# Two-layer fp32 network: retention heads, gated linear recurrence, merge, feed-forward

A Trainium2 kernel in raw Bass, and a series of changes to it. Each change is traced through the code, then its result is given.

Each of two layers runs four retention heads, a gated linear recurrence in two channel groups, a merge and a feed-forward part over 520 tokens held in SBUF. Each product with the weights is built from F32R high and low parts, and PE accumulates it in one of the two slots of `PP`, each slot two PSUM banks. PE counts finished tiles in `p_done`; `t_free` counts the tiles that have been read, and `tile_begin` for tile idx waits until tile idx - 2 is freed. Apart from the weights' high and low parts, which GpSimd makes, the activation engine (ACT) makes the high parts, the table functions and the state DMAs, while DVE makes the low parts, the convolution, the scan and the sums. Scratch buffers `FA`, `R` and `DEC` are reused by phase, and counting semaphores scaled by layer and head order the handovers.

## The inputs

The reference program's inputs, by name, type and shape:

~~~text
x_prompt: float32 [1, 512, 1024]
x_sample: float32 [8, 1, 1024]
state_ret: float32 [2, 8, 4, 256, 512]
state_lru: float32 [2, 8, 1280]
state_conv: float32 [2, 8, 3, 1280]
w_in: float32 [2, 1024, 10752]
norm_mix: float32 [2, 1024]
gn_gain: float32 [2, 2048]
w_ret_out: float32 [2, 2048, 1024]
conv_w: float32 [2, 4, 1280]
conv_b: float32 [2, 1280]
lru_wa: float32 [2, 16, 80, 80]
lru_ba: float32 [2, 1280]
lru_wx: float32 [2, 16, 80, 80]
lru_bx: float32 [2, 1280]
lru_lambda: float32 [2, 1280]
w_lru_out: float32 [2, 1280, 1024]
b_gate: float32 [2, 2, 1024]
w_o: float32 [2, 1024, 1024]
norm_ffn: float32 [2, 1024]
w_gate_up: float32 [2, 1024, 5632]
w_down: float32 [2, 2816, 1024]
norm_final: float32 [1024]
~~~

## The kernel

This version passes the check below. Parts that the changes do not touch are left out, as marked.

~~~python
from contextlib import ExitStack
import concourse.bass as bass
from concourse import mybir
F32 = mybir.dt.float32
F32R = mybir.dt.float32r
ACT = mybir.ActivationFunctionType
ALU = mybir.AluOpType
AX = mybir.AxisListType
P = 128
DEPTH, DM, SEQ, NS = 2, 1024, 512, 8
TOK = SEQ + NS
HALF = TOK // 2
MT = DM // P
HEADS, DK, DV = 4, 256, 512
KT, VT = DK // P, DV // P
TT = SEQ // P
LW, CW, NBLK = 1280, 4, 16
LT = LW // P
GROUPS = 2
GT = LT // GROUPS
DFF = 2816
FH = 2
FT = DFF // P // FH
EPS = 1e-6
UW = 8 * P
BLK = LW // NBLK
BAND = [sorted({(b * BLK + e) // P for b in range(t * P // BLK, (t * P + P - 1) // BLK + 1)
                for e in (0, BLK - 1)}) for t in range(GT)]
QK, GATES = 2 * KT, VT
YG_UNIT = [(MT + 2 * len(BAND[t])) // 2 for t in range(GT)]
MG_UNIT = (2 * MT + GT) // 3
LRU_GATES = [n for t in range(GT) for n in (YG_UNIT[t],) * 2]
assert MG_UNIT * 3 == 2 * MT + GT
K_DOWN = (6, FT - 6)
U_HEAD = QK + VT + GATES + MT // 2
RUNS = ([(HEADS * U_HEAD, (MT,))]
        + [(1, (MT,) * GT + tuple(LRU_GATES) + (MT,) * GT), (MT, (GT,)), (1, tuple(LRU_GATES)),
           (MT, (MG_UNIT,) * 3), (MT, (MT,))] + [(2 * FT, (MT,)), (MT, K_DOWN)] * FH)
B_LRU = HEADS * U_HEAD
X_EARLY = 2
B_X = [[B_LRU + t - (MT // 2 if t < X_EARLY else 0) for t in range(GT)],
       [B_LRU + 3 * GT + t for t in range(GT)]]
B_Y = [B_LRU + GT, B_LRU + 4 * GT + MT]
B_OUT = B_LRU + 4 * GT
B_MERGE = B_LRU + 6 * GT + MT
B_WO = B_MERGE + 3 * MT
B_FFN = B_WO + MT
U_FFN = 2 * FT + 2 * MT
UNITS = B_FFN + FH * U_FFN
assert UNITS == sum(n * len(w) for n, w in RUNS)
T_HEAD = QK + VT + GATES + 2 + MT
C_LRU = HEADS * T_HEAD
C_X = [[C_LRU + t - (MT if t < X_EARLY else 0) for t in range(GT)],
       [C_LRU + 4 * GT + t for t in range(GT)]]
C_Y = [C_LRU + GT, C_LRU + 5 * GT + MT]
C_OUT = C_LRU + 5 * GT
C_MERGE = C_LRU + 8 * GT + MT
C_WO = C_MERGE + 3 * MT
C_FFN = C_WO + MT
T_FFN = 2 * FT + MT
TILES = C_FFN + FH * T_FFN
TILE0 = 2
TG = [0, 1, 4, 2]
T_MEAN, T_VAR = 3, 5
UG = [0, 1, 3, 2]
assert UNITS % 2 == TILES % 2 == U_HEAD % 2 == T_HEAD % 2 == C_MERGE % 2 == B_MERGE % 2 == MT // 2 % 2 == 0
N_SC, N_TK, N_VS, N_TV, N_AT, N_ST = 0, 4, 6, 7, 11, 15
AUX_USES = 17
BANK = [0, 1, 2, 3, 0, 1, 2, 3, 0, 1, 2, 0, 1, 2, 0, 1, 2]
BANK_SO = 3
PREV = [max([m for m in range(n) if BANK[m] == BANK[n]], default=None) for n in range(AUX_USES)]
ST_OFF = [sum(SEQ - P * i for i in range(j)) for j in range(TT + 1)]
SRING, VRING = 4, 2
SUSES = [len(range(r, NS, SRING)) for r in range(SRING)]
PC_GN, PC_CW, PC_CB, PC_BA, PC_BX, PC_BG, PC_SP = 0, 16, 56, 66, 76, 86, 102
PCOLS = 112
def build(nc, wstream, xt, params, norms, tables, dec, kdt, slru, sconv, sret, ident,
          yt, ret_p, ret_s, lru_o, conv_p, conv_s, vscr):
    ctx = ExitStack()
    with ctx:
        def sb(name, shape, dt=F32):
            return ctx.enter_context(nc.sbuf_tensor(name, shape, dt))
        def sem(name):
            return ctx.enter_context(nc.semaphore(name))
        X = sb("residual", [P, MT, TOK])
        XH = sb("x_high", [P, MT, TOK], F32R)
        XL = sb("x_low", [P, MT, TOK], F32R)
        WR = sb("w_raw", [P, 2, UW])
        WH = sb("w_high", [P, 2, UW], F32R)
        WL = sb("w_low", [P, 2, UW], F32R)
        ACC = sb("ret_acc", [P, MT, TOK])
        COS = sb("cos_r", [P, TOK])
        SIN = sb("sin_r", [P, TOK])
        DEC = sb("decay", [P, SEQ])
        RINV = sb("rinv", [P, TOK])
        ONES = sb("ones", [P, P])
        ID = sb("ident_sb", [P, P])
        PAR = sb("params_all", [P, DEPTH, PCOLS])
        CUR = sb("params_cur", [P, PCOLS])
        NRM = sb("norms_all", [P, 2 * DEPTH + 1, MT])
        GAIN = sb("gain_cur", [P, MT])
        GAIN2 = GAIN[:, :].rearrange("p (n two) -> p two n", two=2)
        KDT = sb("kd_all", [P, HEADS, TT + 1])
        KDC = sb("kd_cur", [P, TT + 1])
        GNC = sb("gn_cur", [P, VT])
        SLR = sb("state_lru_sb", [P, LT, NS])
        SCV = sb("state_conv_sb", [P, LT, CW - 1, NS])
        LRO = sb("lru_out_sb", [P, LT, NS + 1])
        CVP = sb("conv_p_sb", [P, LT, CW - 1])
        CVS = sb("conv_s_sb", [P, LT, CW - 1, NS])
        EPST2 = sb("eps", [P, 2])
        EPST, TOUCH = EPST2[:, 0:1], EPST2[:, 1:2]
        KSC = sb("k_sample", [P, KT, NS])
        R_HEAD = 4 * KT * TOK + 2 * TT * DV + 2 * TT * DK + 2 * ST_OFF[TT]
        R = sb("split_scratch", [P, max(R_HEAD, 2 * FT * TOK, (2 * MT - 1) * TOK + 2 * GT * TOK)], F32R)
        def rview(off, a, b):
            return R[:, off:off + a * b].rearrange("p (a b) -> p a b", a=a)
        QH, QL, KH, KL = (rview(i * KT * TOK, KT, TOK) for i in range(4))
        o = 4 * KT * TOK
        VH, VL = rview(o, TT, DV), rview(o + TT * DV, TT, DV)
        OGH, OGL = rview(o, VT, TOK), rview(o + VT * TOK, VT, TOK)
        o += 2 * VT * TOK
        KDH, KDL = rview(o, TT, DK), rview(o + TT * DK, TT, DK)
        o += 2 * TT * DK
        STH, STL = R[:, o:o + ST_OFF[TT]], R[:, o + ST_OFF[TT]:o + 2 * ST_OFF[TT]]
        XCH, XCL = (rview(i * GT * TOK, GT, TOK) for i in range(2))
        GLH, GLL = (rview((2 * MT - 1 + i * GT) * TOK, GT, TOK) for i in range(2))
        MH, ML = rview(0, MT, TOK), rview(MT * TOK, MT, TOK)
        AH, AL = rview(0, FT, TOK), rview(FT * TOK, FT, TOK)
        sizes = [("qk", 2 * KT * TOK), ("vo", VT * TOK), ("sg", VT * TOK), ("rt", 2 * TOK),
                 ("s", 3 * KT * DV), ("t", KT * DV), ("vb", VRING * DV), ("s3", KT * DV), ("sum", TOK)]
        FA = sb("scratch", [P, sum(n for _, n in sizes)])
        at, pos = {}, 0
        for name, n in sizes:
            at[name] = pos
            pos += n
        def fview(off, a, b):
            return FA[:, off:off + a * b].rearrange("p (a b) -> p a b", a=a)
        QF, KF = fview(at["qk"], KT, TOK), fview(at["qk"] + KT * TOK, KT, TOK)
        SQ4 = fview(at["t"], VT, TOK)
        VF = OF = fview(at["vo"], VT, TOK)
        SG = fview(at["sg"], VT, TOK)
        STF = FA[:, at["sg"]:at["sg"] + ST_OFF[TT]]
        RT = fview(at["rt"], 2, TOK)
        SF = fview(at["rt"], KT, DV)
        SS = [fview(at["s"] + r * KT * DV, KT, DV) for r in range(3)] + [fview(at["s3"], KT, DV)]
        TS = [fview(at["t"], KT, DV), fview(at["rt"], KT, DV)]
        VB = fview(at["vb"], VRING, DV)
        VS = FA[0:NS, at["t"]:at["t"] + DV]
        SUM = RSTD = FA[:, at["sum"]:at["sum"] + TOK]
        SSQ = FA[:, at["s3"]:at["s3"] + TOK]
        SQT = fview(at["rt"], 2, TOK)
        e_, z_, z2, acc = (DEC[:, LT * i:LT * (i + 1)] for i in range(4))
        ACCL = fview(0, MT, TOK)
        o = MT * TOK
        XCF = fview(o, GT, TOK)
        o += GT * TOK
        LA, IX, YF, AF = (fview(o + 2 * i * TOK, 2, TOK) for i in range(4))
        o += 8 * TOK
        DF, HF, XR = (FA[:, o + i * TOK:o + (i + 1) * TOK] for i in range(3))
        assert o + 3 * TOK <= pos
        ZM = fview(MT * TOK, 4, TOK)
        MG = FA[:, (MT + 4) * TOK:(MT + 5) * TOK]
        BG = CUR[:, PC_BG:PC_BG + 2 * MT].rearrange("p (w n two) -> p w two n", w=2, two=2)
        FG = fview(0, 2, TOK)
        FF = FA[:, 2 * TOK:3 * TOK]
        PP = ctx.enter_context(nc.psum_tensor("proj", [P, 2, 2, 512], F32))
        AUX = ctx.enter_context(nc.psum_tensor("aux", [P, 4, 512], F32))
        names = ("go_pool go_pe setup_ld boot w_split w_used p_done t_free "
                 "rope_done qk_high qk_low st_high st_low aux_mm aux_free kv_high kv_low "
                 "vs_st dec_ld trig_ld silu_g t_mul s_new so_done gn_sum centred gn_sq gn_sd var_rd og_full og_high "
                 "og_low sfin_st sq_mm state_ld xc_full xc_high xc_low gate_r gate_i th_full d_full "
                 "w_sqrt y_gelu gl_full gl_high gl_low small_rd small_st sg_m mg_full mg_high mg_low "
                 "x_full x_sq x_high_s x_low_s x_sd f_silu f_full f_high f_low ones_ok y_full y_st").split()
        s = {n: sem(n) for n in names}
        w_ld = [sem(f"w_loaded{j}") for j in range(2)]
# ... lines 177 to 179 left out
        v_ld = [sem(f"vb_loaded{j}") for j in range(VRING)]
        def halves(ap):
            return ap.rearrange("p (t b) -> p t b", t=2)
        def pair_row(t, i, j):
            return t[:, :, :].rearrange("p (n two) t -> p two n t", two=2)[:, j, bass.ds(i, 1), :].rearrange(
                "p a t -> p (a t)")
        def slot(idx):
            return (TILE0 + idx) % 2
        def pp(idx):
            return PP[:, slot(idx), :, 0:HALF]
        def runs():
            base = 0
            for times, blocks in RUNS:
                if len(blocks) % 2 and times > 1:
                    times, blocks = times // 2, blocks * 2
                yield base, times, blocks
                base += times * len(blocks)
# ... lines 197 to 230 left out
        def _(pe):
            def product(outs, w, blk, xs, first, last):
                started = blk
                for n, (wt, xi) in enumerate(((WH, 0), (WH, 1), (WL, 0))):
# ... lines 235 to 240 left out
                return m
            def tile_begin(tb, idx):
                pe.wait_ge(s["t_free"], tb + (idx - 1))
            def unit_begin(ub, u):
                pe.wait_ge(s["w_split"], ub + (u + 3))
            def pairs(hi, lo, k):
                return [(hi[:, k, c * HALF:(c + 1) * HALF], lo[:, k, c * HALF:(c + 1) * HALF])
                        for c in range(2)]
            def whole(ub, u, tb, idx, hi, lo, made=None, count=0, midway=None, variances=None):
                unit_begin(ub, u)
                if variances is not None:
                    pe.wait_ge(s["var_rd"], variances)
                else:
                    tile_begin(tb, idx)
                outs = [PP[:, slot(idx), c, 0:HALF] for c in range(2)]
                for k in range(MT):
                    if made is not None:
                        pe.wait_ge(made, count + (k + 1))
                    if midway and k == MT // 2:
                        midway()
                    m = product(outs, u % 2, k, pairs(hi, lo, k), k == 0, k == MT - 1)
                m.then_inc(s["p_done"], 1)
            def spread(ub, u, size, tb, idx, hi, lo, ks, q):
                tile_begin(tb, idx)
                outs = [PP[:, slot(idx), c, 0:HALF] for c in range(2)]
                for k in ks:
                    if q % size == 0:
                        unit_begin(ub, u + q // size)
                    m = product(outs, (u + q // size) % 2, q % size, pairs(hi, lo, k),
                                k == ks[0], k == ks[-1])
                    q += 1
                m.then_inc(s["p_done"], 1)
                return q
            def column_sums(tb, idx, src):
                tile_begin(tb, idx)
                for c in range(2):
                    m = pe.matmul(PP[:, slot(idx), c, 0:HALF], ONES[:], src[:, c * HALF:(c + 1) * HALF],
                                  start=True, stop=True)
                m.then_inc(s["p_done"], 1)
            def norm_sums():
                for c in range(2):
                    m = pe.matmul(AUX[:, c, 0:HALF], ONES[:], SSQ[:, c * HALF:(c + 1) * HALF],
                                  start=True, stop=True)
                m.then_inc(s["sq_mm"], 1)
            pe.sem_inc(s["p_done"], TILE0)
            pe.sem_inc(s["w_used"], 2)
            pe.wait_ge(s["ones_ok"], 1)
            pe.wait_ge(s["setup_ld"], 16 * 4)
            with pe.Fori(0, DEPTH) as layer:
                ub0, tb0 = layer * UNITS, layer * TILES + TILE0
                def ret_out(hh, ub, u0, tb, i0):
                    for m_ in range(MT):
                        if m_ % 2 == 0:
                            unit_begin(ub, u0 + m_ // 2)
                        tile_begin(tb, i0 + m_)
                        outs = [PP[:, slot(i0 + m_), c, 0:HALF] for c in range(2)]
                        for k in range(VT):
                            if m_ == 0:
                                pe.wait_ge(s["og_low"], hh * VT + (k + 1 - VT))
                            m = product(outs, (u0 + m_ // 2) % 2, (m_ % 2) * VT + k, pairs(OGH, OGL, k),
                                        k == 0, k == VT - 1)
                        m.then_inc(s["p_done"], 1)
                def x_tile(g, t):
                    whole(ub0, B_X[g][t], tb0, C_X[g][t], XH, XL,
                          variances=(layer + 1) * HEADS if g == 0 and t == 1 else None)
                def one_head(head, first):
                    hh = layer * HEADS + head
                    if first:
# ... lines 309 to 312 left out
                    for i in range(QK):
                        if first and i == 0:
                            whole(ub, i, tb, i, XH, XL, s["x_low_s"], layer * (2 * MT))
                            norm_sums()
                        else:
                            whole(ub, i, tb, i, XH, XL, variances=hh if i == 1 and not first else None)
                    if not first:
                        ret_out(hh, ub, QK, tb, QK)
                    for i in range(VT):
                        whole(ub, uv + i, tb, v0 + i, XH, XL)
                    pe.wait_ge(s["qk_low"], hh * 2 + 2)
                    def aux_begin(n):
                        if PREV[n] is not None:
                            pe.wait_ge(s["aux_free"], hh * AUX_USES + (PREV[n] + 1))
# ... lines 327 to 348 left out
                    def v_by_token(j):
                        aux_begin(N_TV + j)
                        for e in range(VT):
                            m = pe.transpose(AUX[:, BANK[N_TV + j], e * P:(e + 1) * P],
                                             VF[:, e, j * P:(j + 1) * P], ID[:])
                        m.then_inc(s["aux_mm"], 1)
                    def gate(e, midway=None):
                        whole(ub, uv + VT + UG[e], tb, v0 + VT + TG[e], XH, XL, midway=midway)
# ... lines 357 to 410 left out
                def y_gates(g):
                    for t in range(GT):
                        u, idx = B_Y[g] + 2 * t, C_Y[g] + 3 * t
                        q = spread(ub0, u, YG_UNIT[t], tb0, idx, XH, XL, range(MT), 0)
                        pe.wait_ge(s["xc_low"], layer * LT + (g * GT + BAND[t][-1] + 1))
                        for w in range(2):
                            q = spread(ub0, u, YG_UNIT[t], tb0, idx + 1 + w, XCH, XCL, BAND[t], q)
                def lru_out(u, units, idx, tiles):
                    pe.wait_ge(s["w_split"], ub0 + (u + 3) + units)
                    pe.wait_ge(s["t_free"], tb0 + (idx - 1) + tiles)
                    outs = [PP[:, slot(idx), c, 0:HALF] for c in range(2)]
                    for k in range(GT):
                        m = product(outs, u % 2, k, pairs(GLH, GLL, k), k == 0, k == GT - 1)
                    m.then_inc(s["p_done"], 1)
# ... lines 425 to 479 left out
        def _(dve):
            tt, ts, stt = dve.tensor_tensor, dve.tensor_scalar, dve.scalar_tensor_tensor
            def done(tb, idx):
                dve.wait_ge(s["p_done"], tb + (idx + 1))
            def norm_low(x, xh, xl, gain, j, first):
                if first:
                    ts(SSQ, SQT[:, j, :], 1.0, None, ALU.mult)
                else:
                    tt(SSQ, SSQ, SQT[:, j, :], ALU.add)
                return stt(xl, x, gain, xh.bitcast(F32), ALU.mult, ALU.subtract)
            def root_inverse(dst):
                return dve.reciprocal(dst, dst)
# ... lines 492 to 502 left out
            with dve.Fori(0, DEPTH) as layer:
# ... lines 504 to 509 left out
                dve.drain()
                dve.wait_ge(s["trig_ld"], layer * 32 + 32)
                tt(COS[:], COS[:], RINV[:], ALU.mult)
                tt(SIN[:], SIN[:], RINV[:], ALU.mult)
                def ret_tail(hh):
                    dve.wait_ge(s["gn_sd"], hh)
                    root_inverse(RSTD).then_inc(s["t_free"], 1)
                    dve.drain()
                    for e in range(VT):
                        tt(SG[:, e, :], SG[:, e, :], RSTD, ALU.mult).then_inc(s["og_full"], 1)
                    dve.drain()
                def og_split(hh):
                    for e in range(VT):
                        dve.wait_ge(s["og_high"], hh * VT + (e + 1 - VT))
                        stt(OGL[:, e, :], SG[:, e, :], GNC[:, e:e + 1], OGH[:, e, :].bitcast(F32),
                            ALU.mult, ALU.subtract).then_inc(s["og_low"], 1)
                def ret_add(tb, i0, m_):
                    done(tb, i0 + m_)
                    tt(halves(ACC[:, m_, :]), pp(i0 + m_), halves(ACC[:, m_, :]), ALU.add
                       ).then_inc(s["t_free"], 1)
                def one_head(head, first):
                    hh = layer * HEADS + head
                    tb, v0 = (tb0, QK) if first else (tb0 - MT + head * T_HEAD, QK + MT)
# ... lines 533 to 535 left out
                    if not first:
                        ret_tail(hh)
                    dve.wait_ge(s["sfin_st"], hh * 16 + 16)
                    def low(dst, src, hi, scale, n):
                        dve.wait_ge(s["qk_high"], hh * 2 + n)
                        stt(dst, src, scale, hi.bitcast(F32), ALU.mult, ALU.subtract
                            ).then_inc(s["qk_low"], 1)
# ... lines 543 to 554 left out
                    def new_gain():
                        if not first:
                            og_split(hh)
                            dve.drain()
                        dve.tensor_copy(GNC[:], CUR[:, bass.ds(head * VT + PC_GN, VT)])
# ... lines 560 to 573 left out
                    def aux(n):
                        dve.wait_ge(s["aux_mm"], hh * AUX_USES + (n + 1))
# ... lines 576 to 589 left out
                    def v_low(j):
                        dve.wait_ge(s["kv_high"], hh * 2 * TT + (TT + j + 1))
                        tt(VL[:, j, :], AUX[:, BANK[N_TV + j], :], VH[:, j, :].bitcast(F32), ALU.subtract
                           ).then_inc(s["kv_low"], 1)
                        dve.drain().then_inc(s["aux_free"], 1)
# ... lines 595 to 602 left out
                    def gate(e):
                        done(tb, g0 + TG[e])
                        tt(halves(SG[:, e, :]), pp(g0 + TG[e]), halves(RINV[:]), ALU.mult
                           ).then_inc(s["t_free"], 1)
                    def new_state(b):
                        r = b % SRING
                        dve.wait_ge(s_ld[r], hh * (16 * SUSES[r]) + 16 * (b // SRING + 1))
                        dve.wait_ge(s["t_mul"], hh * NS + (b + 1))
                        stt(SS[r], SS[r], KDC[:, TT:TT + 1], TS[b % 2], ALU.mult, ALU.add
                            ).then_inc(s["s_new"], 1)
                    def attended(e):
                        aux(N_AT + e)
                        ts(OF[:, e, 0:SEQ], AUX[:, BANK[N_AT + e], :], 1.0, None, ALU.mult
                           ).then_inc(s["aux_free"], 1)
                    def final_state(d):
                        aux(N_ST + d)
                        ts(SF[:, d, :], AUX[:, BANK[N_ST + d], :], 1.0, None, ALU.mult
                           ).then_inc(s["aux_free"], 1)
# ... lines 621 to 638 left out
                    for e in range(VT):
                        m = stt(halves(OF[:, e, :]), pp(g0 + T_MEAN), -1.0 / DV, halves(OF[:, e, :]),
                                ALU.mult, ALU.add)
                        if e == VT // 2 - 1:
                            m.then_inc(s["centred"], 1)
                    m.then_inc(s["t_free"], 1)
                    dve.wait_ge(s["gn_sq"], hh * 2 + 2)
                    dve.tensor_reduce(SUM, SQ4.rearrange("p e t -> p t e"), AX.X, ALU.add
                                      ).then_inc(s["gn_sum"], 1)
                    gate(2)
                    final_state(1)
                    dve.wait_ge(s["silu_g"], hh * VT + VT)
                    tt(SG, SG, OF, ALU.mult)
                one_head(0, True)
# ... lines 653 to 656 left out
                def read_x(g, t, dst):
                    done(tb0, C_X[g][t])
                    tt(halves(dst), pp(C_X[g][t]), halves(RINV[:]), ALU.mult).then_inc(s["t_free"], 1)
                XR_EARLY = [XR, HF]
                def conv(g, t):
                    early = g == 0 and t < X_EARLY
                    xr = XR_EARLY[t] if early else XR
                    c = g * GT + t
                    def cw(j):
                        return CUR[:, PC_CW + c * CW + j:PC_CW + c * CW + j + 1]
                    dve.drain()
                    if not early:
                        read_x(g, t, XR)
                        dve.drain()
                    ts(XCF[:, t, :], xr, cw(CW - 1), CUR[:, PC_CB + c:PC_CB + c + 1],
                       ALU.mult, ALU.add)
                    dve.tensor_copy(CVP[:, c, :], xr[:, SEQ - CW + 1:SEQ])
                    dve.tensor_copy(CVS[:, c, 0:CW - 2, :], SCV[:, c, 1:CW - 1, :])
                    dve.tensor_copy(CVS[:, c, CW - 2, :], xr[:, SEQ:TOK])
                    for j in range(CW - 1):
                        d = CW - 1 - j
                        dve.drain()
                        stt(XCF[:, t, d:SEQ], xr[:, 0:SEQ - d], cw(j), XCF[:, t, d:SEQ],
                            ALU.mult, ALU.add)
                        m = stt(XCF[:, t, SEQ:TOK], SCV[:, c, j, :], cw(j), XCF[:, t, SEQ:TOK],
                                ALU.mult, ALU.add)
                    m.then_inc(s["xc_full"], 1)
                def conv_low(g, t):
                    dve.drain()
                    dve.wait_ge(s["xc_high"], layer * LT + (g * GT + t + 1))
                    tt(XCL[:, t, :], XCF[:, t, :], XCH[:, t, :].bitcast(F32), ALU.subtract
                       ).then_inc(s["xc_low"], 1)
                lam = CUR[:, PC_SP:PC_SP + LT]
                def series(n):
                    tt(acc, acc, z2, ALU.mult)
                    dve.drain()
                    ts(acc, acc, 1.0 / n, None, ALU.add)
                    dve.drain()
                for r in range(SRING):
                    dve.wait_ge(s_st[r], (layer + 1) * (16 * SUSES[r] * HEADS) + 16)
                read_x(0, 0, XR_EARLY[0])
                og_split((layer + 1) * HEADS)
                read_x(0, 1, XR_EARLY[1])
                dve.wait_ge(s["sfin_st"], (layer + 1) * (16 * HEADS) + 16)
                dve.wait_ge(s["state_ld"], layer * 32 + 32)
                dve.wait_ge(s["small_st"], layer * 48 + 16)
                ts(z_, e_, 2.0, None, ALU.add)
                dve.drain()
                dve.reciprocal(z_, z_)
                dve.drain()
                tt(z_, z_, e_, ALU.mult)
                dve.drain()
                tt(z2, z_, z_, ALU.mult)
                dve.memset(acc, 1.0 / 19)
                dve.drain()
                for m_ in range(MT):
                    ret_add(tb0, C_LRU - MT + X_EARLY, m_)
                    if m_ == 2:
                        conv(0, 0)
                    elif m_ == 5:
                        conv(0, 1)
                        conv_low(0, 0)
                    else:
                        for n in {0: (17, 15), 1: (13,), 3: (11, 9), 4: (7,), 6: (5, 3), 7: (1,)}[m_]:
                            series(n)
                tt(acc, acc, z_, ALU.mult)
                ts(e_, lam, -8.0, 0.0, ALU.mult, ALU.max)
                dve.drain()
                stt(lam, acc, 16.0, e_, ALU.mult, ALU.add)
                def read_y(g, t):
                    dve.drain()
                    done(tb0, C_Y[g] + 3 * t)
                    tt(halves(YF[:, t % 2, :]), pp(C_Y[g] + 3 * t), halves(RINV[:]), ALU.mult
                       ).then_inc(s["t_free"], 1)
                def use_gates(g, t):
                    b, c = t % 2, g * GT + t
                    dve.wait_ge(s["gate_r"], layer * LT + (c + 1))
                    ts(LA[:, b, :], LA[:, b, :], CUR[:, PC_SP + c:PC_SP + c + 1], None, ALU.mult
                       ).then_inc(s["t_free"], 1)
                    dve.wait_ge(s["gate_i"], layer * LT + (c + 1))
                    tt(IX[:, b, :], IX[:, b, :], XCF[:, t, :], ALU.mult).then_inc(s["t_free"], 1)
                def one_less_a2(g, t):
                    b = t % 2
                    dve.drain()
                    dve.wait_ge(s["th_full"], layer * LT + (g * GT + t + 1))
                    tt(DF, AF[:, b, :], AF[:, b, :], ALU.mult)
                    dve.drain()
                    stt(DF, DF, 1.0, LA[:, b, :], ALU.add, ALU.mult).then_inc(s["d_full"], 1)
                def scan(g, t):
                    b, c = t % 2, g * GT + t
                    dve.drain()
                    tt(HF[:, SEQ:TOK], AF[:, b, SEQ:TOK], SLR[:, c, :], ALU.mult)
                    dve.wait_ge(s["w_sqrt"], layer * LT + (c + 1))
                    tt(IX[:, b, :], IX[:, b, :], DF, ALU.mult)
                    dve.drain()
                    dve.tensor_tensor_scan(HF[:, 0:SEQ], AF[:, b, 0:SEQ], IX[:, b, 0:SEQ], 0.0,
                                           ALU.mult, ALU.add)
                    tt(HF[:, SEQ:TOK], HF[:, SEQ:TOK], IX[:, b, SEQ:TOK], ALU.add)
                    dve.drain()
                    dve.tensor_copy(LRO[:, c, :], HF[:, SEQ - 1:TOK])
                    dve.wait_ge(s["y_gelu"], layer * LT + (c + 1))
                    tt(YF[:, b, :], YF[:, b, :], HF, ALU.mult).then_inc(s["gl_full"], 1)
                def gated_low(g, t):
                    dve.drain()
                    dve.wait_ge(s["gl_high"], layer * LT + (g * GT + t + 1))
                    tt(GLL[:, t, :], YF[:, t % 2, :], GLH[:, t, :].bitcast(F32), ALU.subtract
                       ).then_inc(s["gl_low"], 1)
                def y_gates(g, first=None):
                    for t in range(GT):
                        read_y(g, t)
                        if t:
                            scan(g, t - 1)
                        elif first:
                            first()
                        use_gates(g, t)
                        if t:
                            gated_low(g, t - 1)
                        one_less_a2(g, t)
# ... lines 775 to 781 left out
                conv_low(1, 0)
                conv(1, 1)
                gated_low(0, GT - 1)
                for t in range(2, GT):
                    conv(1, t)
                    conv_low(1, t - 1)
                conv_low(1, GT - 1)
                with dve.Fori(0, MT // 2) as i:
                    for j in range(2):
                        dve.wait_ge(s["p_done"], tb0 + (C_OUT + j + 1) + 2 * i)
                        ts(halves(pair_row(ACCL, i, j)), pp(C_OUT + j), 1.0, None, ALU.mult
                           ).then_inc(s["t_free"], 1)
                y_gates(1)
                scan(1, GT - 1)
                gated_low(1, GT - 1)
                dve.drain().then_inc(s["small_rd"], 1)
                with dve.Fori(0, MT // 2) as i:
                    for j in range(2):
                        idx = C_MERGE + 3 * j
                        dve.drain()
                        for w in range(2):
                            dve.wait_ge(s["p_done"], tb0 + (idx + w + 1) + 6 * i)
                            tt(halves(ZM[:, 2 * j + w, :]), pp(idx + w), halves(RINV[:]), ALU.mult
                               ).then_inc(s["t_free"], 1)
                        lru = pair_row(ACCL, i, j)
                        dve.wait_ge(s["sg_m"], layer * (2 * MT) + (2 * j + 2) + 4 * i)
                        tt(ZM[:, 2 * j, :], ZM[:, 2 * j, :], pair_row(ACC, i, j), ALU.mult)
                        dve.wait_ge(s["p_done"], tb0 + (idx + 3) + 6 * i)
                        tt(halves(lru), pp(idx + 2), halves(lru), ALU.add).then_inc(s["t_free"], 1)
                        dve.drain()
                        tt(ZM[:, 2 * j + 1, :], ZM[:, 2 * j + 1, :], lru, ALU.mult)
                        dve.drain()
                        tt(MG, ZM[:, 2 * j, :], ZM[:, 2 * j + 1, :], ALU.add).then_inc(s["mg_full"], 1)
                        dve.wait_ge(s["mg_high"], layer * MT + (j + 1) + 2 * i)
                        tt(pair_row(ML, i, j), MG, pair_row(MH, i, j).bitcast(F32),
                           ALU.subtract).then_inc(s["mg_low"], 1)
                dve.drain()
                dve.memset(ACC[:], 0.0)
# ... lines 820 to 832 left out
                def next_norm(idx, n):
                    dve.drain()
                    dve.memset(SSQ, 0.0)
                    dve.tensor_copy(GAIN[:], NRM[:, bass.ds(layer * 2 + n, 1), :].rearrange("p a n -> p (a n)"))
                    dve.drain()
# ... lines 838 to 872 left out
        def _(act):
            copy, A = ACT.Copy, act.activation
            def apart():
                act.wait_ge(s["boot"], 1)
# ... lines 877 to 885 left out
            for m in range(MT):
# ... lines 887 to 889 left out
                A(SQT[:, m % 2, :], X[:, m, :], ACT.Square)
                A(XH[:, m, :], X[:, m, :], copy, scale=GAIN[:, m:m + 1]).then_inc(s["x_high_s"], 1)
                act.drain()
            def norm_root(n):
                act.wait_ge(s["sq_mm"], n)
                A(halves(RINV[:]), AUX[:, 0:2, 0:HALF], ACT.Sqrt, bias=EPST, scale=1.0 / DM
                  ).then_inc(s["x_sd"], 1)
            with act.Fori(0, DEPTH) as layer:
                tb0 = layer * TILES + TILE0
                nb = layer * (2 * MT)
                act.dma_start(COS[:], tables[0]).then_inc(s["trig_ld"], 16)
                act.dma_start(SIN[:], tables[1]).then_inc(s["trig_ld"], 16)
                act.dma_start(SLR[:], slru[bass.ds(layer, 1)].rearrange("a p c b -> (a p) c b")
                              ).then_inc(s["state_ld"], 16)
                act.dma_start(SCV[:], sconv[bass.ds(layer, 1)].rearrange("a p c j b -> (a p) c j b")
                              ).then_inc(s["state_ld"], 16)
                norm_root(layer * 2 + 1)
                def ret_tail(hh, tb, var):
                    act.wait_ge(s["p_done"], tb + (var + 1))
                    A(halves(RSTD), pp(var), ACT.Sqrt, bias=EPST, scale=1.0 / DV
                      ).then_inc(s["gn_sd"], 1)
                    act.drain().then_inc(s["var_rd"], 1)
                    for e in range(VT):
                        act.wait_ge(s["og_full"], hh * VT + (e + 1 - VT))
                        A(OGH[:, e, :], SG[:, e, :], copy, scale=GNC[:, e:e + 1]).then_inc(s["og_high"], 1)
                def one_head(head, first):
                    hh = layer * HEADS + head
                    tb, v0 = (tb0, QK) if first else (tb0 - MT + head * T_HEAD, QK + MT)
                    g0 = v0 + VT
                    def state(dram, b):
                        return dram[bass.ds(layer, 1), b, bass.ds(head, 1)].rearrange(
                            "l h (d p) e -> p (l h d) e", p=P)
                    def load_state(b):
                        act.dma_start(SS[b % SRING], state(sret, b)).then_inc(s_ld[b % SRING], 16)
                    def load_vb(b):
                        act.dma_start(VB[:, b % VRING, :],
                                      vscr[b:b + 1, :].broadcast_to([P, DV])
                                      ).then_inc(v_ld[b % VRING], 16)
                    act.dma_start(DEC[:], dec[bass.ds(head, 1)].rearrange("a p n -> (a p) n")
                                  ).then_inc(s["dec_ld"], 16)
                    if not first:
                        ret_tail(hh, tb, -1)
# ... lines 932 to 944 left out
                    def v_high(j):
                        act.wait_ge(s["aux_mm"], hh * AUX_USES + (N_TV + j + 1))
                        A(VH[:, j, :], AUX[:, BANK[N_TV + j], :], copy).then_inc(s["kv_high"], 1)
# ... lines 948 to 956 left out
                    def silu(e):
                        act.wait_ge(s["t_free"], tb + (g0 + TG[e] + 1))
                        A(SG[:, e, :], SG[:, e, :], ACT.Silu).then_inc(s["silu_g"], 1)
                    for b in range(NS):
# ... lines 961 to 969 left out
                        if SRING - 1 <= b < NS - 1:
                            n = b + 1 - SRING
                            act.wait_ge(s_st[n % SRING], hh * (16 * SUSES[n % SRING]) + 16 * (n // SRING + 2))
                            act.wait_ge(s["so_done"], hh * NS + (n + 1))
                            load_state(b + 1)
                        if b:
                            act.wait_ge(s["s_new"], hh * NS + b)
                            act.dma_start(state(ret_s, b - 1), SS[(b - 1) % SRING]
                                          ).then_inc(s_st[(b - 1) % SRING], 16)
                        if b in (1, 2, 3):
                            silu((0, 1, 3)[b - 1])
                    act.wait_ge(s["s_new"], hh * NS + NS)
                    act.dma_start(state(ret_s, NS - 1), SS[(NS - 1) % SRING]
                                  ).then_inc(s_st[(NS - 1) % SRING], 16)
                    half = VT // 2
                    act.wait_ge(s_st[SRING - 1], (hh + 1) * (16 * SUSES[SRING - 1]) + 16)
                    act.wait_ge(s["centred"], hh + 1)
                    A(SQ4[:, 0:half, :], OF[:, 0:half, :], ACT.Square).then_inc(s["gn_sq"], 1)
                    act.wait_ge(s["t_free"], tb + (g0 + T_MEAN + 1))
                    A(SQ4[:, half:VT, :], OF[:, half:VT, :], ACT.Square).then_inc(s["gn_sq"], 1)
                    silu(2)
                    act.wait_ge(s["aux_free"], hh * AUX_USES + (N_ST + KT))
                    act.dma_start(ret_p[bass.ds(layer, 1), bass.ds(head, 1)].rearrange(
                        "l h (d p) e -> p (l h d) e", p=P), SF).then_inc(s["sfin_st"], 16)
                one_head(0, True)
                with act.Fori(1, HEADS) as head:
                    one_head(head, False)
                A(e_, CUR[:, PC_SP:PC_SP + LT], ACT.Abs)
                act.drain()
                A(e_, e_, ACT.Exp, scale=-1.0)
                ret_tail((layer + 1) * HEADS, tb0, C_LRU - MT - 1)
                def conv_high(g, t):
                    act.wait_ge(s["xc_full"], layer * LT + (g * GT + t + 1))
                    A(XCH[:, t, :], XCF[:, t, :], copy).then_inc(s["xc_high"], 1)
                def gated_high(g, t):
                    act.wait_ge(s["gl_full"], layer * LT + (g * GT + t + 1))
                    A(GLH[:, t, :], YF[:, t % 2, :], copy).then_inc(s["gl_high"], 1)
                def y_gates(g):
                    for t in range(GT):
                        b, c, idx = t % 2, g * GT + t, C_Y[g] + 3 * t
                        act.wait_ge(s["p_done"], tb0 + (idx + 2))
                        A(halves(LA[:, b, :]), pp(idx + 1), ACT.Sigmoid,
                          bias=CUR[:, PC_BA + c:PC_BA + c + 1]).then_inc(s["gate_r"], 1)
                        act.wait_ge(s["p_done"], tb0 + (idx + 3))
                        A(halves(IX[:, b, :]), pp(idx + 2), ACT.Sigmoid,
                          bias=CUR[:, PC_BX + c:PC_BX + c + 1]).then_inc(s["gate_i"], 1)
                        if t:
                            gated_high(g, t - 1)
                        act.wait_ge(s["t_free"], tb0 + (idx + 2))
                        A(AF[:, b, :], LA[:, b, :], ACT.Exp, scale=-1.0)
                        act.drain()
                        A(LA[:, b, :], LA[:, b, :], ACT.Tanh).then_inc(s["th_full"], 1)
                        A(YF[:, b, :], YF[:, b, :], ACT.Gelu_apprx_tanh).then_inc(s["y_gelu"], 1)
                        act.wait_ge(s["d_full"], layer * LT + (c + 1))
                        A(DF, DF, ACT.Sqrt).then_inc(s["w_sqrt"], 1)
                for t in range(GT):
                    conv_high(0, t)
# ... lines 1027 to 1032 left out
                gated_high(1, GT - 1)
                act.wait_ge(s["small_rd"], layer + 1)
                for dram, src in ((lru_o, LRO), (conv_p, CVP)):
                    act.dma_start(dram[bass.ds(layer, 1)].rearrange("a p c b -> (a p) c b"), src[:]
                                  ).then_inc(s["small_st"], 16)
                act.dma_start(conv_s[bass.ds(layer, 1)].rearrange("a p c j b -> (a p) c j b"), CVS[:]
                              ).then_inc(s["small_st"], 16)
                A(TOUCH, EPST, ACT.Sigmoid)
                with act.Fori(0, MT // 2) as i:
                    for j in range(2):
                        for w in range(2):
                            act.wait_ge(s["t_free"], tb0 + (C_MERGE + 3 * j + w + 1) + 6 * i)
                            apart()
                            A(ZM[:, 2 * j + w, :], ZM[:, 2 * j + w, :], ACT.Sigmoid,
# ... lines 1047 to 1050 left out
                def normed(full, high, i, j):
                    act.wait_ge(s["x_full"], full + 2 * i)
                    act.wait_ge(s["x_low_s"], high - 2 + 2 * i)
                    apart()
                    x1, h1 = pair_row(X, i, j), pair_row(XH, i, j)
                    A(SQT[:, j, :], x1, ACT.Square)
                    A(h1, x1, copy, scale=GAIN2[:, j, bass.ds(i, 1)]).then_inc(s["x_high_s"], 1)
                    act.drain()
# ... lines 1059 to 1090 left out
    def tile(w, col, rows, put=0):
        for i, r in enumerate(rows):
            out[n, :, (put + i) * P:(put + i + 1) * P] = w[r * P:(r + 1) * P, col:col + P]
    def spread(size, tiles):
        nonlocal n
        blocks = [(w, col, r) for w, col, rows in tiles for r in rows]
        for q, (w, col, r) in enumerate(blocks):
            tile(w, col, [r], q % size)
            if q % size == size - 1:
                n += 1
        assert len(blocks) % size == 0
    for l in range(DEPTH):
        def ret_out(h):
            nonlocal n
            for m in range(0, MT, 2):
                for j in range(2):
                    tile(w_ret_out[l], (m + j) * P, range(h * VT, (h + 1) * VT), j * VT)
                n += 1
# ... lines 1109 to 1122 left out
        def x_branch(g, t0, t1):
            nonlocal n
            for t in range(t0, t1):
                tile(w_in[l], off[4] + g * wide + t * P, range(MT))
                n += 1
        def y_gates(g):
            gates = []
            for w in (wa, wx):
                full = np.zeros((wide, wide), np.float32)
                for b in range(NBLK // GROUPS):
                    full[b * BLK:(b + 1) * BLK, b * BLK:(b + 1) * BLK] = w[l, g * (NBLK // GROUPS) + b]
                gates.append(full)
            for t in range(GT):
                spread(YG_UNIT[t], [(w_in[l], off[5] + g * wide + t * P, range(MT))]
                       + [(full, t * P, BAND[t]) for full in gates])
# ... lines 1138 to 1180 left out
def kernel(x_prompt, x_sample, state_ret, state_lru, state_conv, w_in, norm_mix, gn_gain, w_ret_out,
# ... lines 1182 to 1189 left out
    def chan(a):
        a = arr(a)
        return np.moveaxis(a.reshape(a.shape[:-1] + (-1, P)), -1, -2)
# ... lines 1193 to 1212 left out
    for name, a in ins.items():
        a = np.ascontiguousarray(a)
        arrays["in_" + name] = a
        aps[name] = nc.dram_tensor("in_" + name, a.shape, F32, kind="ExternalInput").ap()
    for name, shape in outs.items():
        aps[name] = nc.dram_tensor("out_" + name, shape, F32, kind="ExternalOutput").ap()
    aps["vscr"] = nc.dram_tensor("v_rows", (NS, DV), F32, kind="Internal").ap()
# ... lines 1220 to 1232 left out
~~~

## The check

Each version is built for the chip and then run in the instruction-level simulator with its race detector on. The run must end, and the outputs must be finite and agree with the reference within bounds. A version can fail by a data race (a PSUM bank conflict among them), a semaphore race, a deadlock, NaN or inf, wrong values, a read of memory that it has not written, or a refusal by the build. The simulator fills memory that was never written with NaN and refuses most reads of bytes that still belong to an earlier tile.

## Change 1, to the kernel above

~~~diff
--- before.py
+++ after.py
@@ -168,7 +168,7 @@
         AUX = ctx.enter_context(nc.psum_tensor("aux", [P, 4, 512], F32))
         names = ("go_pool go_pe setup_ld boot w_split w_used p_done t_free "
                  "rope_done qk_high qk_low st_high st_low aux_mm aux_free kv_high kv_low "
-                 "vs_st dec_ld trig_ld silu_g t_mul s_new so_done gn_sum centred gn_sq gn_sd var_rd og_full og_high "
+                 "vs_st dec_ld trig_ld silu_g t_mul s_new so_done gn_sum centred gn_sq gn_sd og_full og_high "
                  "og_low sfin_st sq_mm state_ld xc_full xc_high xc_low gate_r gate_i th_full d_full "
                  "w_sqrt y_gelu gl_full gl_high gl_low small_rd small_st sg_m mg_full mg_high mg_low "
                  "x_full x_sq x_high_s x_low_s x_sd f_silu f_full f_high f_low ones_ok y_full y_st").split()
@@ -301,8 +301,7 @@
                                         k == 0, k == VT - 1)
                         m.then_inc(s["p_done"], 1)
                 def x_tile(g, t):
-                    whole(ub0, B_X[g][t], tb0, C_X[g][t], XH, XL,
-                          variances=(layer + 1) * HEADS if g == 0 and t == 1 else None)
+                    whole(ub0, B_X[g][t], tb0, C_X[g][t], XH, XL)
                 def one_head(head, first):
                     hh = layer * HEADS + head
                     if first:
@@ -315,7 +314,7 @@
                             whole(ub, i, tb, i, XH, XL, s["x_low_s"], layer * (2 * MT))
                             norm_sums()
                         else:
-                            whole(ub, i, tb, i, XH, XL, variances=hh if i == 1 and not first else None)
+                            whole(ub, i, tb, i, XH, XL)
                     if not first:
                         ret_out(hh, ub, QK, tb, QK)
                     for i in range(VT):
@@ -908,7 +907,6 @@
                     act.wait_ge(s["p_done"], tb + (var + 1))
                     A(halves(RSTD), pp(var), ACT.Sqrt, bias=EPST, scale=1.0 / DV
                       ).then_inc(s["gn_sd"], 1)
-                    act.drain().then_inc(s["var_rd"], 1)
                     for e in range(VT):
                         act.wait_ge(s["og_full"], hh * VT + (e + 1 - VT))
                         A(OGH[:, e, :], SG[:, e, :], copy, scale=GNC[:, e:e + 1]).then_inc(s["og_high"], 1)
~~~

The change deletes the var_rd semaphore and its drain, so the PE tile that reuses the variance tile's half of PP now waits on t_free through tile_begin. Two things are to be checked: whether the t_free count awaited there implies that the activation engine's Sqrt has finished reading pp(var), and whether DVE reaches root_inverse in ret_tail without needing the tile that PE is holding back.

In `ret_tail` the Sqrt reads `pp(var)`, writes RSTD and carries `then_inc(s["gn_sd"], 1)`. DVE waits for `gn_sd` and then issues `root_inverse(RSTD).then_inc(s["t_free"], 1)`. Every printed `t_free` increment is DVE's, in tile order. For head 1, tb = 2 - 8 + 22 = 16, the variance tile is idx -1, and its freeing takes the count to 16. `tile_begin(tb, 1)` asks for tb + (1 - 1) = 16. After the last head, `x_tile(0, 1)` is idx 81 and asks for tb0 + 80, which freeing idx 79 reaches. The Trainium skill's page "PSUM — Partial Sum Buffer" says an update attached to an engine instruction fires on completion, so the count implies that the Sqrt has read its tile.

The Sqrt waits for `p_done` at tb + (var + 1) = tb, which the variance tile itself supplies. The held tile, idx 1, would raise `p_done` to tb + 2, and neither the Sqrt nor `root_inverse` asks for that. DVE therefore frees idx -1 with PE parked. The `var_rd` lookup left in `whole` sits behind `variances is not None` and is not reached.

Verdict: it passes the check.

Result: the version passed the check.

## Change 2, on top of change 1

~~~diff
--- before.py
+++ after.py
@@ -246,12 +246,9 @@
             def pairs(hi, lo, k):
                 return [(hi[:, k, c * HALF:(c + 1) * HALF], lo[:, k, c * HALF:(c + 1) * HALF])
                         for c in range(2)]
-            def whole(ub, u, tb, idx, hi, lo, made=None, count=0, midway=None, variances=None):
+            def whole(ub, u, tb, idx, hi, lo, made=None, count=0, midway=None):
                 unit_begin(ub, u)
-                if variances is not None:
-                    pe.wait_ge(s["var_rd"], variances)
-                else:
-                    tile_begin(tb, idx)
+                tile_begin(tb, idx)
                 outs = [PP[:, slot(idx), c, 0:HALF] for c in range(2)]
                 for k in range(MT):
                     if made is not None:
@@ -512,7 +509,7 @@
                 tt(SIN[:], SIN[:], RINV[:], ALU.mult)
                 def ret_tail(hh):
                     dve.wait_ge(s["gn_sd"], hh)
-                    root_inverse(RSTD).then_inc(s["t_free"], 1)
+                    root_inverse(RSTD)
                     dve.drain()
                     for e in range(VT):
                         tt(SG[:, e, :], SG[:, e, :], RSTD, ALU.mult).then_inc(s["og_full"], 1)
@@ -907,6 +904,7 @@
                     act.wait_ge(s["p_done"], tb + (var + 1))
                     A(halves(RSTD), pp(var), ACT.Sqrt, bias=EPST, scale=1.0 / DV
                       ).then_inc(s["gn_sd"], 1)
+                    act.drain().then_inc(s["t_free"], 1)
                     for e in range(VT):
                         act.wait_ge(s["og_full"], hh * VT + (e + 1 - VT))
                         A(OGH[:, e, :], SG[:, e, :], copy, scale=GNC[:, e:e + 1]).then_inc(s["og_high"], 1)
~~~

The change drops the variances argument of whole and moves the variance tile's t_free increment from DVE's root_inverse to a drain on the activation engine after its Sqrt. Two things are to be checked: whether root_inverse still runs only after Sqrt has written RSTD, and whether t_free increments from two engines stay ordered, so that every awaited count names the same freed tiles.

The Sqrt keeps `then_inc(s["gn_sd"], 1)`, and DVE's `dve.wait_ge(s["gn_sd"], hh)` still stands directly before `root_inverse(RSTD)`. The new drain lies behind the Sqrt and takes no part in that pair, so RSTD is written before it is read.

For head 1, tb = 2 - 8 + 22 = 16, and `tile_begin(tb, 1)` makes PE wait for `t_free` at 16. The step from 15 to 16, for variance tile idx -1, is now ACT's drain. Every other printed increment is DVE's, so the next one, for idx 0, is meant to give 17. That DVE increment needs `gn_sd` and the finished idx 0, which PE completes before it waits for idx 1. No printed line between the two makes DVE wait for the drain or for PE's wait. DVE can pass `ret_tail` and free idx 0 while the drain is pending.

Either engine can thus supply the sixteenth count, which is a semaphore race on `t_free`. On a chip this wait would do no harm, because both updates follow the Sqrt's `gn_sd` and the half of `PP` has been read in either order.

Verdict: it fails with a semaphore race.

Result: the version failed with a semaphore race.

~~~text
SemaphoreRace: DVE (I-7342) increments semaphore 107:t_free from 16 to 17 and is not ordered after PE (I-2407)'s wait for it >= 16, which can be met by Activation (I-9072) (incremented it to 16) and also by this update: on hardware the wait may pass after either.
~~~

## Change 3, to the kernel above

~~~diff
--- before.py
+++ after.py
@@ -169,7 +169,7 @@
         names = ("go_pool go_pe setup_ld boot w_split w_used p_done t_free "
                  "rope_done qk_high qk_low st_high st_low aux_mm aux_free kv_high kv_low "
                  "vs_st dec_ld trig_ld silu_g t_mul s_new so_done gn_sum centred gn_sq gn_sd var_rd og_full og_high "
-                 "og_low sfin_st sq_mm state_ld xc_full xc_high xc_low gate_r gate_i th_full d_full "
+                 "og_low sfin_st sq_mm state_ld xc_full xc_high xc_low lam_exp gate_r gate_i th_full d_full "
                  "w_sqrt y_gelu gl_full gl_high gl_low small_rd small_st sg_m mg_full mg_high mg_low "
                  "x_full x_sq x_high_s x_low_s x_sd f_silu f_full f_high f_low ones_ok y_full y_st").split()
         s = {n: sem(n) for n in names}
@@ -658,7 +658,7 @@
                     done(tb0, C_X[g][t])
                     tt(halves(dst), pp(C_X[g][t]), halves(RINV[:]), ALU.mult).then_inc(s["t_free"], 1)
                 XR_EARLY = [XR, HF]
-                def conv(g, t):
+                def conv(g, t, then=None):
                     early = g == 0 and t < X_EARLY
                     xr = XR_EARLY[t] if early else XR
                     c = g * GT + t
@@ -668,6 +668,8 @@
                     if not early:
                         read_x(g, t, XR)
                         dve.drain()
+                        if then:
+                            then()
                     ts(XCF[:, t, :], xr, cw(CW - 1), CUR[:, PC_CB + c:PC_CB + c + 1],
                        ALU.mult, ALU.add)
                     dve.tensor_copy(CVP[:, c, :], xr[:, SEQ - CW + 1:SEQ])
@@ -700,15 +702,6 @@
                 dve.wait_ge(s["sfin_st"], (layer + 1) * (16 * HEADS) + 16)
                 dve.wait_ge(s["state_ld"], layer * 32 + 32)
                 dve.wait_ge(s["small_st"], layer * 48 + 16)
-                ts(z_, e_, 2.0, None, ALU.add)
-                dve.drain()
-                dve.reciprocal(z_, z_)
-                dve.drain()
-                tt(z_, z_, e_, ALU.mult)
-                dve.drain()
-                tt(z2, z_, z_, ALU.mult)
-                dve.memset(acc, 1.0 / 19)
-                dve.drain()
                 for m_ in range(MT):
                     ret_add(tb0, C_LRU - MT + X_EARLY, m_)
                     if m_ == 2:
@@ -716,8 +709,19 @@
                     elif m_ == 5:
                         conv(0, 1)
                         conv_low(0, 0)
+                    elif m_ == 0:
+                        dve.wait_ge(s["lam_exp"], layer + 1)
+                        ts(z_, e_, 2.0, None, ALU.add)
+                        dve.memset(acc, 1.0 / 19)
+                        dve.drain()
+                        dve.reciprocal(z_, z_)
+                        dve.drain()
+                        tt(z_, z_, e_, ALU.mult)
+                        dve.drain()
+                        tt(z2, z_, z_, ALU.mult)
+                        dve.drain()
                     else:
-                        for n in {0: (17, 15), 1: (13,), 3: (11, 9), 4: (7,), 6: (5, 3), 7: (1,)}[m_]:
+                        for n in {1: (17, 15, 13), 3: (11, 9), 4: (7,), 6: (5, 3), 7: (1,)}[m_]:
                             series(n)
                 tt(acc, acc, z_, ALU.mult)
                 ts(e_, lam, -8.0, 0.0, ALU.mult, ALU.max)
@@ -994,10 +998,10 @@
                 one_head(0, True)
                 with act.Fori(1, HEADS) as head:
                     one_head(head, False)
+                ret_tail((layer + 1) * HEADS, tb0, C_LRU - MT - 1)
                 A(e_, CUR[:, PC_SP:PC_SP + LT], ACT.Abs)
                 act.drain()
-                A(e_, e_, ACT.Exp, scale=-1.0)
-                ret_tail((layer + 1) * HEADS, tb0, C_LRU - MT - 1)
+                A(e_, e_, ACT.Exp, scale=-1.0).then_inc(s["lam_exp"], 1)
                 def conv_high(g, t):
                     act.wait_ge(s["xc_full"], layer * LT + (g * GT + t + 1))
                     A(XCH[:, t, :], XCF[:, t, :], copy).then_inc(s["xc_high"], 1)
~~~

The change moves the activation engine's Abs and Exp on e_ behind ret_tail, signals Exp through a new semaphore lam_exp, shifts DVE's z_, z2 and acc setup into the ret_add loop, and gives conv an optional callback. Two things are to be checked: whether lam_exp orders every access to e_ across the two engines, and whether z2 and acc are complete before series(17) and the terms keep their order.

`e_` is `DEC[:, 0:10]`. ACT writes it with Abs, drains, and rewrites it with Exp, which carries `then_inc(s["lam_exp"], 1)`: one increment per layer, against DVE's wait for layer + 1. DVE's reads in `ts(z_, e_, 2.0, None, ALU.add)` and `tt(z_, z_, e_, ALU.mult)`, its overwrite `ts(e_, lam, -8.0, 0.0, ALU.mult, ALU.max)` and its rewrite of `lam`, which Abs reads, all lie behind that wait. `ret_tail` ahead of Abs waits only for earlier work: the `og_high` counts it raises are those that `og_split` has consumed before the loop. Exp then has nothing more to wait for, so no circle forms. Later ACT waits on `t_free` from `use_gates` keep the next layer's load of DEC behind these reads.

At m_ = 0 DVE sets z_ and acc, drains, takes the reciprocal, drains, multiplies by `e_`, drains, squares into z2 and drains again. `series(17)` comes at m_ = 1. The keys 1, 3, 4, 6, 7 are exactly the values that reach the `else`, and their terms run 17, 15, 13, 11, 9, 7, 5, 3, 1. No caller passes `then`.

Verdict: it passes the check.

Result: the version passed the check.

## Change 4, on top of change 3

~~~diff
--- before.py
+++ after.py
@@ -112,7 +112,7 @@
         EPST, TOUCH = EPST2[:, 0:1], EPST2[:, 1:2]
         KSC = sb("k_sample", [P, KT, NS])
         R_HEAD = 4 * KT * TOK + 2 * TT * DV + 2 * TT * DK + 2 * ST_OFF[TT]
-        R = sb("split_scratch", [P, max(R_HEAD, 2 * FT * TOK, (2 * MT - 1) * TOK + 2 * GT * TOK)], F32R)
+        R = sb("split_scratch", [P, max(R_HEAD + 2 * KT * NS, 2 * FT * TOK, (2 * MT - 1) * TOK + 2 * GT * TOK)], F32R)
         def rview(off, a, b):
             return R[:, off:off + a * b].rearrange("p (a b) -> p a b", a=a)
         QH, QL, KH, KL = (rview(i * KT * TOK, KT, TOK) for i in range(4))
@@ -123,6 +123,9 @@
         KDH, KDL = rview(o, TT, DK), rview(o + TT * DK, TT, DK)
         o += 2 * TT * DK
         STH, STL = R[:, o:o + ST_OFF[TT]], R[:, o + ST_OFF[TT]:o + 2 * ST_OFF[TT]]
+        QS = R[:, R_HEAD:R_HEAD + 2 * KT * NS].rearrange("p (d b two) -> p d b two", d=KT, two=2)
+        SH, SL = ([rview((2 * i + r) * KT * DV, KT, DV) for r in range(2)] for i in range(2))
+        assert 4 * KT * DV <= 4 * KT * TOK
         XCH, XCL = (rview(i * GT * TOK, GT, TOK) for i in range(2))
         GLH, GLL = (rview((2 * MT - 1 + i * GT) * TOK, GT, TOK) for i in range(2))
         MH, ML = rview(0, MT, TOK), rview(MT * TOK, MT, TOK)
@@ -786,15 +789,18 @@
                 conv_low(1, 0)
                 conv(1, 1)
                 gated_low(0, GT - 1)
-                for t in range(2, GT):
+                for t in range(2, GT - 1):
                     conv(1, t)
                     conv_low(1, t - 1)
+                def read_out(m_):
+                    done(tb0, C_OUT + m_)
+                    ts(halves(ACCL[:, m_, :]), pp(C_OUT + m_), 1.0, None, ALU.mult).then_inc(s["t_free"], 1)
+                conv(1, GT - 1, lambda: read_out(0))
+                read_out(1)
+                conv_low(1, GT - 2)
                 conv_low(1, GT - 1)
-                with dve.Fori(0, MT // 2) as i:
-                    for j in range(2):
-                        dve.wait_ge(s["p_done"], tb0 + (C_OUT + j + 1) + 2 * i)
-                        ts(halves(pair_row(ACCL, i, j)), pp(C_OUT + j), 1.0, None, ALU.mult
-                           ).then_inc(s["t_free"], 1)
+                for m_ in range(2, MT):
+                    read_out(m_)
                 y_gates(1)
                 scan(1, GT - 1)
                 gated_low(1, GT - 1)
~~~

The change declares views QS, SH and SL in R, unrolls the loop copying PP tiles into ACCL, and issues read_out(0) and read_out(1) among the last group-1 conv steps. Two things are to be checked: whether PE can finish tiles C_OUT and C_OUT + 1 without the xc_low increments that DVE issues later, and whether the early ACCL writes touch no bytes still in use.

C_OUT is 88 + 25 = 113, and C_X[1] covers tiles 108 to 112. `lru_out` multiplies GLH and GLL of group 0, whose last low part is `gated_low(0, GT - 1)`, issued before the loop. Tile 113 needs tile 111 freed, which `read_x` in `conv(1, 3)` does. Tile 114 needs tile 112, which `read_x` in `conv(1, GT - 1)` frees just before `then()` runs `read_out(0)`. PE's waits on `xc_low` for group 1 belong to `y_gates(1)`, whose tiles begin at C_Y[1] = 121, behind 113 to 120. So neither tile needs the later `conv_low` calls. `t_free` still rises in tile order 112, 113, 114, and the unrolled `done` and slot parity equal those of the loop.

`ACCL[:, 0, :]` and `ACCL[:, 1, :]` are FA columns 0 to 1039, which only QF, finished with the heads, and the later FG share here. XCF starts at column 4160, and LA, IX, YF, AF, DF, HF and XR lie above it. R keeps its 13000 columns, since R_HEAD + 32 = 12896, and QS, SH and SL have no reader.

Verdict: it passes the check.

Result: the version passed the check.

## Change 5, on top of change 3

~~~diff
--- before.py
+++ after.py
@@ -998,10 +998,10 @@
                 one_head(0, True)
                 with act.Fori(1, HEADS) as head:
                     one_head(head, False)
-                ret_tail((layer + 1) * HEADS, tb0, C_LRU - MT - 1)
                 A(e_, CUR[:, PC_SP:PC_SP + LT], ACT.Abs)
                 act.drain()
-                A(e_, e_, ACT.Exp, scale=-1.0).then_inc(s["lam_exp"], 1)
+                A(e_, e_, ACT.Exp, scale=-1.0)
+                ret_tail((layer + 1) * HEADS, tb0, C_LRU - MT - 1)
                 def conv_high(g, t):
                     act.wait_ge(s["xc_full"], layer * LT + (g * GT + t + 1))
                     A(XCH[:, t, :], XCF[:, t, :], copy).then_inc(s["xc_high"], 1)
~~~

The change puts the activation engine's Abs and Exp on e_ back ahead of the final ret_tail and takes the lam_exp increment off the Exp. Two things are to be checked: whether the Exp's write of e_ is ordered before DVE's first read of it, and whether DVE's wait for lam_exp to reach layer + 1 is met by some increment in every layer.

ACT now issues Abs, a drain, Exp and then `ret_tail`, where `act.drain().then_inc(s["var_rd"], 1)` stands ahead of the four OGH copies that raise `og_high`. The Trainium skill's page "PSUM — Partial Sum Buffer" states that a drain waits for the engine to go idle. DVE's `og_split((layer + 1) * HEADS)` waits for those copies before the `ret_add` loop, so Exp's write of `e_` precedes DVE's first read.

The only increment of `lam_exp` in the version it starts from sat on that Exp, and it is gone. In layer 0 DVE runs `ret_add` for m_ = 0, freeing tile 82, so `t_free` is 2 + 83 = 85. It then meets `dve.wait_ge(s["lam_exp"], layer + 1)`, which asks for 1 of a semaphore at 0.

PE can still produce tiles 83 and 84, whose waits ask for 84 and 85. Tile 85 asks for `t_free` at 86, which `ret_add` for m_ = 1 would give, behind DVE's wait. ACT's `conv_high(0, 0)` waits for `xc_full` from `conv(0, 0)` at m_ = 2, also behind it. All three engines stand still.

Verdict: it deadlocks.

Result: the version deadlocked.

~~~text
DeadlockException: Deadlock detected!
simulate(): machine quiescent with 43 timeline(s) still parked — deadlock:
  core 0 I-3730: parked on DeviceAcquire { device: Engine { engine: PE, component: WAIT_STAGE }, role: OTHER, parts: DeviceParts { mask: 65535, mode: 0 } }
  core 0 I-3730: parked on SemWait { wait: SyncWait { sync_type: semaphore, id: 107, ant_name: Some("t_free"), wait_mode: sem_ge_reg, wait_value: None, wait_reg: Some("PE_tmp_3727") }, receive_overhead_ns: 29 }
  core 0 I-3731: parked on DeviceAcquire { device: Engine { engine: PE, component: WAIT_STAGE }, role: OTHER, parts: DeviceParts { mask: 65535, mode: 0 } }
  core 0 I-3732: parked on DeviceAcquire { device: Engine { engine: PE, component: WAIT_STAGE }, role: OTHER, parts: DeviceParts { mask: 65535, mode: 0 } }
[cut]
~~~

## Change 6, on top of change 4

~~~diff
--- before.py
+++ after.py
@@ -72,6 +72,7 @@
 ST_OFF = [sum(SEQ - P * i for i in range(j)) for j in range(TT + 1)]
 SRING, VRING = 4, 2
 SUSES = [len(range(r, NS, SRING)) for r in range(SRING)]
+GELU_A, GELU_B = (2 / 3.141592653589793) ** 0.5, 0.044715
 PC_GN, PC_CW, PC_CB, PC_BA, PC_BX, PC_BG, PC_SP = 0, 16, 56, 66, 76, 86, 102
 PCOLS = 112
 def build(nc, wstream, xt, params, norms, tables, dec, kdt, slru, sconv, sret, ident,
@@ -112,7 +113,7 @@
         EPST, TOUCH = EPST2[:, 0:1], EPST2[:, 1:2]
         KSC = sb("k_sample", [P, KT, NS])
         R_HEAD = 4 * KT * TOK + 2 * TT * DV + 2 * TT * DK + 2 * ST_OFF[TT]
-        R = sb("split_scratch", [P, max(R_HEAD + 2 * KT * NS, 2 * FT * TOK, (2 * MT - 1) * TOK + 2 * GT * TOK)], F32R)
+        R = sb("split_scratch", [P, max(R_HEAD, 2 * FT * TOK, (2 * MT - 1) * TOK + 2 * GT * TOK)], F32R)
         def rview(off, a, b):
             return R[:, off:off + a * b].rearrange("p (a b) -> p a b", a=a)
         QH, QL, KH, KL = (rview(i * KT * TOK, KT, TOK) for i in range(4))
@@ -123,9 +124,6 @@
         KDH, KDL = rview(o, TT, DK), rview(o + TT * DK, TT, DK)
         o += 2 * TT * DK
         STH, STL = R[:, o:o + ST_OFF[TT]], R[:, o + ST_OFF[TT]:o + 2 * ST_OFF[TT]]
-        QS = R[:, R_HEAD:R_HEAD + 2 * KT * NS].rearrange("p (d b two) -> p d b two", d=KT, two=2)
-        SH, SL = ([rview((2 * i + r) * KT * DV, KT, DV) for r in range(2)] for i in range(2))
-        assert 4 * KT * DV <= 4 * KT * TOK
         XCH, XCL = (rview(i * GT * TOK, GT, TOK) for i in range(2))
         GLH, GLL = (rview((2 * MT - 1 + i * GT) * TOK, GT, TOK) for i in range(2))
         MH, ML = rview(0, MT, TOK), rview(MT * TOK, MT, TOK)
@@ -161,7 +159,8 @@
         LA, IX, YF, AF = (fview(o + 2 * i * TOK, 2, TOK) for i in range(4))
         o += 8 * TOK
         DF, HF, XR = (FA[:, o + i * TOK:o + (i + 1) * TOK] for i in range(3))
-        assert o + 3 * TOK <= pos
+        GF = fview(o + 3 * TOK, 2, TOK)
+        assert o + 5 * TOK <= pos
         ZM = fview(MT * TOK, 4, TOK)
         MG = FA[:, (MT + 4) * TOK:(MT + 5) * TOK]
         BG = CUR[:, PC_BG:PC_BG + 2 * MT].rearrange("p (w n two) -> p w two n", w=2, two=2)
@@ -173,7 +172,7 @@
                  "rope_done qk_high qk_low st_high st_low aux_mm aux_free kv_high kv_low "
                  "vs_st dec_ld trig_ld silu_g t_mul s_new so_done gn_sum centred gn_sq gn_sd var_rd og_full og_high "
                  "og_low sfin_st sq_mm state_ld xc_full xc_high xc_low lam_exp gate_r gate_i th_full d_full "
-                 "w_sqrt y_gelu gl_full gl_high gl_low small_rd small_st sg_m mg_full mg_high mg_low "
+                 "w_sqrt y_square y_inner y_tanh gl_full gl_high gl_low small_rd small_st sg_m mg_full mg_high mg_low "
                  "x_full x_sq x_high_s x_low_s x_sd f_silu f_full f_high f_low ones_ok y_full y_st").split()
         s = {n: sem(n) for n in names}
         w_ld = [sem(f"w_loaded{j}") for j in range(2)]
@@ -735,6 +734,12 @@
                     done(tb0, C_Y[g] + 3 * t)
                     tt(halves(YF[:, t % 2, :]), pp(C_Y[g] + 3 * t), halves(RINV[:]), ALU.mult
                        ).then_inc(s["t_free"], 1)
+                def gelu_inner(g, t):
+                    b = t % 2
+                    dve.drain()
+                    dve.wait_ge(s["y_square"], layer * LT + (g * GT + t + 1))
+                    stt(GF[:, b, :], GF[:, b, :], 1 / GELU_B, YF[:, b, :], ALU.add, ALU.mult
+                        ).then_inc(s["y_inner"], 1)
                 def use_gates(g, t):
                     b, c = t % 2, g * GT + t
                     dve.wait_ge(s["gate_r"], layer * LT + (c + 1))
@@ -752,6 +757,8 @@
                 def scan(g, t):
                     b, c = t % 2, g * GT + t
                     dve.drain()
+                    dve.wait_ge(s["y_tanh"], layer * LT + (c + 1))
+                    stt(YF[:, b, :], GF[:, b, :], 1.0, YF[:, b, :], ALU.add, ALU.mult)
                     tt(HF[:, SEQ:TOK], AF[:, b, SEQ:TOK], SLR[:, c, :], ALU.mult)
                     dve.wait_ge(s["w_sqrt"], layer * LT + (c + 1))
                     tt(IX[:, b, :], IX[:, b, :], DF, ALU.mult)
@@ -761,8 +768,7 @@
                     tt(HF[:, SEQ:TOK], HF[:, SEQ:TOK], IX[:, b, SEQ:TOK], ALU.add)
                     dve.drain()
                     dve.tensor_copy(LRO[:, c, :], HF[:, SEQ - 1:TOK])
-                    dve.wait_ge(s["y_gelu"], layer * LT + (c + 1))
-                    tt(YF[:, b, :], YF[:, b, :], HF, ALU.mult).then_inc(s["gl_full"], 1)
+                    stt(YF[:, b, :], YF[:, b, :], 0.5, HF, ALU.mult, ALU.mult).then_inc(s["gl_full"], 1)
                 def gated_low(g, t):
                     dve.drain()
                     dve.wait_ge(s["gl_high"], layer * LT + (g * GT + t + 1))
@@ -775,6 +781,7 @@
                             scan(g, t - 1)
                         elif first:
                             first()
+                        gelu_inner(g, t)
                         use_gates(g, t)
                         if t:
                             gated_low(g, t - 1)
@@ -1017,6 +1024,8 @@
                 def y_gates(g):
                     for t in range(GT):
                         b, c, idx = t % 2, g * GT + t, C_Y[g] + 3 * t
+                        act.wait_ge(s["t_free"], tb0 + (idx + 1))
+                        A(GF[:, b, :], YF[:, b, :], ACT.Square).then_inc(s["y_square"], 1)
                         act.wait_ge(s["p_done"], tb0 + (idx + 2))
                         A(halves(LA[:, b, :]), pp(idx + 1), ACT.Sigmoid,
                           bias=CUR[:, PC_BA + c:PC_BA + c + 1]).then_inc(s["gate_r"], 1)
@@ -1029,7 +1038,8 @@
                         A(AF[:, b, :], LA[:, b, :], ACT.Exp, scale=-1.0)
                         act.drain()
                         A(LA[:, b, :], LA[:, b, :], ACT.Tanh).then_inc(s["th_full"], 1)
-                        A(YF[:, b, :], YF[:, b, :], ACT.Gelu_apprx_tanh).then_inc(s["y_gelu"], 1)
+                        act.wait_ge(s["y_inner"], layer * LT + (c + 1))
+                        A(GF[:, b, :], GF[:, b, :], ACT.Tanh, scale=GELU_A * GELU_B).then_inc(s["y_tanh"], 1)
                         act.wait_ge(s["d_full"], layer * LT + (c + 1))
                         A(DF, DF, ACT.Sqrt).then_inc(s["w_sqrt"], 1)
                 for t in range(GT):
~~~

The change replaces Gelu_apprx_tanh with Square, Tanh and DVE arithmetic through a new buffer GF, with semaphores y_square, y_inner and y_tanh, and drops QS, SH and SL. Two things are to be checked: whether GF's bytes, shared with SS[3], SSQ and RSTD, are free whenever GF is live, and whether the waits of gelu_inner, scan and the activation engine's y_gates form no cycle.

GF spans FA columns 12480 to 13519; SS[3] is 12400 to 13423, SSQ 12400 to 12919, and RSTD starts at 13424. ACT's Square, the first writer, waits for `t_free` from `read_y`. On DVE that lies behind the `s_st` waits for the state stores and behind the last `tt(SG[:, e, :], SG[:, e, :], RSTD, ALU.mult)`. SSQ is cleared again by `next_norm`, after the scans. Row b is reused by Square only after `read_y(g, t)`, and `scan(g, t - 2)`, its last reader, was issued one iteration earlier and drained.

Per t, DVE runs `read_y`, `scan(g, t - 1)`, `gelu_inner`, `use_gates`, `gated_low(g, t - 1)`, `one_less_a2`. Square's own wait is for `read_y`, and ACT's work for t - 1 ahead of it needs no DVE step after `read_y`, so `y_square` comes before anything `gelu_inner` blocks. ACT's `gated_high(g, t - 1)` needs the scan already passed. The GF Tanh needs `y_inner`, and Sqrt needs `d_full`, both from the same t. `y_tanh` and `w_sqrt` are consumed only in the next scan. Each new semaphore gains 10 per layer, matching layer * LT. The arithmetic gives 0.5·y·(1 + tanh(A·(y + B·y³))).

Verdict: it passes the check.

Result: the version passed the check.
